# A change to a kernel

A Trainium2 kernel in raw Bass. Each change is traced through the code before it is run; then its result is given, and at the end why.

## The inputs

From the reference program:

~~~python
D_MODEL = 1024
BATCH = 1
SEQ = 1024
DEPTH = 4
F32 = jnp.float32
GRID_W = 64
CTX_LEN = 256
N_MIXERS = 3
N_LAYERS_RWKV = (DEPTH + 2) // 3
N_LAYERS_NA = (DEPTH + 1) // 3
N_LAYERS_S5 = DEPTH // 3
D_INNER = D_MODEL
NORM_EPS = 1e-6
RWKV_HEAD_DIM = 64
RWKV_HEADS = D_INNER // RWKV_HEAD_DIM
RWKV_DECAY_LORA = 64
RWKV_ICLR_LORA = 64
RWKV_GN_EPS = 64e-5
RWKV_N_MIX = 6
NA_HEAD_DIM = 64
NA_HEADS = D_INNER // NA_HEAD_DIM
NA_KH_MAX = 8
NA_KW = 16
S5_GROUP = 16
S5_GROUPS = D_INNER // S5_GROUP
S5_STATE = 64
S5_DT_MIN = 1e-3
S5_DT_MAX = 1e-1
kernel_name = "hybrid_rwkv7_natten_s5_prefix_block"
~~~

The reference program's inputs, by name, type and shape:

~~~text
x: float32 [1, 1024, 1024]
c: float32 [1, 1024]
ctx: float32 [1, 256, 1024]
c_ctx: float32 [1024]
norm_g: float32 [4, 1024]
w_mod: float32 [4, 1024, 3072]
b_mod: float32 [4, 3072]
rwkv_mu: float32 [2, 6, 1024]
rwkv_w_rkvg: float32 [2, 4, 1024, 1024]
rwkv_w0: float32 [2, 2, 1024]
rwkv_w1: float32 [2, 2, 1024, 64]
rwkv_w2: float32 [2, 2, 64, 1024]
rwkv_a0: float32 [2, 2, 1024]
rwkv_a1: float32 [2, 2, 1024, 64]
rwkv_a2: float32 [2, 2, 64, 1024]
rwkv_k_k: float32 [2, 1024]
rwkv_k_a: float32 [2, 1024]
rwkv_r_k: float32 [2, 16, 64]
rwkv_ln_w: float32 [2, 1024]
rwkv_ln_b: float32 [2, 1024]
rwkv_w_out: float32 [2, 1024, 1024]
na_w_in: float32 [1, 1024, 4096]
na_q_g: float32 [1, 64]
na_k_g: float32 [1, 64]
na_rpb: float32 [1, 16, 15, 31]
na_w_out: float32 [1, 1024, 1024]
s5_w_in: float32 [1, 1024, 2048]
s5_lam_re: float32 [1, 2, 64, 64]
s5_lam_im: float32 [1, 2, 64, 64]
s5_log_dt: float32 [1, 2, 64]
s5_b_re: float32 [1, 64, 64, 16]
s5_b_im: float32 [1, 64, 64, 16]
s5_c_re: float32 [1, 64, 16, 64]
s5_c_im: float32 [1, 64, 16, 64]
s5_d: float32 [1, 1024]
s5_w_glu: float32 [1, 1024, 1024]
s5_b_glu: float32 [1, 1024]
s5_w_out: float32 [1, 1024, 1024]
~~~

## The kernel

This version passes the check below. Parts that the changes do not touch are left out, as marked.

~~~python
import numpy as np
import concourse.bass as bass
from concourse import mybir
from contextlib import ExitStack
F32 = mybir.dt.float32
I32 = mybir.dt.int32
ALU = mybir.AluOpType
ACT = mybir.ActivationFunctionType
AXX = mybir.AxisListType.X
D = 1024
P = 128
KT = D // P
NCTX, NLAT = 256, 1024
T = NCTX + NLAT
SEGS = [(0, NCTX), (NCTX, T)]
BANK = 512
CHUNKS = [(0, 512), (512, 1024), (1024, T)]
# ... lines 18 to 20 left out
C = 64
NCH = T // C
W = 128
NPAR = 15
(P_MU, P_W0, P_A0, P_KK, P_KA, P_RK, P_LNW, P_LNB) = (0, 6, 8, 10, 11, 12, 13, 14)
class Arena:
    def __init__(self, tensor, cols):
        self.tensor, self.cols, self.at = tensor, cols, 0
    def take(self, *shape):
        n = int(np.prod(shape))
        assert self.at + n <= self.cols, f"arena: {self.at} + {n} > {self.cols}"
        v = self.tensor[:, self.at:self.at + n]
        self.at += n
        if len(shape) == 2:
            v = v.rearrange("p (a b) -> p a b", b=shape[1])
        if len(shape) == 3:
            v = v.rearrange("p (a b c) -> p a b c", b=shape[1], c=shape[2])
        if len(shape) == 4:
            v = v.rearrange("p (a b c d) -> p a b c d", b=shape[1], c=shape[2], d=shape[3])
        return v
# ... lines 41 to 63 left out
def hold(k, eng):
    eng.sem_inc(k.held, 1)
def flat(v):
    return v.rearrange("p a b -> p (a b)")
def dram_tile(ap, i):
    return ap[bass.ds(i, 1)].rearrange("o p c -> (o p) c")
# ... lines 70 to 79 left out
    k.arena.at = mark
# ... lines 81 to 85 left out
        sem = lambda n, credit=0: es.semaphore(n, credit)
# ... lines 87 to 129 left out
def norm(nc, k, layer, h, src):
    sq = k.arena.take(2, T)
    rstd = k.arena.take(T)
    with Phase(nc) as es:
        sem = lambda n: es.semaphore(n)
# ... lines 135 to 166 left out
        def _(dve):
            dve.wait_ge(mm_done, KT)
            nc.vector.tensor_scalar(rstd, k.psf[:, 0:T], 1.0 / D, EPS, ALU.mult, ALU.add).then_inc(ms_done, 1)
# ... lines 170 to 182 left out
def dense_to_dram(nc, k, h, weights, n_strips, dst, chunked=False):
    strips, stage = k.arena.take(2, KT * P), k.arena.take(2, T)
    with Phase(nc) as es:
        sem = lambda n, credit=0: es.semaphore(n, credit)
# ... lines 187 to 192 left out
        def _(sp):
            with sp.Fori(0, n_strips // 2) as i:
                for u in range(2):
                    sp.wait_ge(mm_done[u], i + 1)
                    sp.dma_start(strips[:, u, :], dram_tile(weights, i * 2 + u)).then_inc(w_in[u], 16)
# ... lines 198 to 205 left out
        def _(act):
            with act.Fori(0, n_strips // 2) as i:
                for u in range(2):
# ... lines 209 to 214 left out
                    nc.scalar.copy(out, in_).then_inc(ev_done[u], 1)
                    act.wait_ge(ev_done[u], i + 2)
                    act.dma_start(dram_tile(dst, i * 2 + u), stage[:, u, :]).then_inc(stored[u], 16)
            for u in range(2):
                act.wait_ge(stored[u], n_strips // 2 * 16 + 16)
def dense_residual(nc, k, layer, o, weights, src, dst, chunked=False):
    strips, stage, xin = k.arena.take(2, KT * P), k.arena.take(2, T), k.arena.take(2, T)
    n = KT // 2
    with Phase(nc) as es:
        sem = lambda n, credit=0: es.semaphore(n, credit)
# ... lines 225 to 231 left out
        def _(sp):
            with sp.Fori(0, n) as i:
                for u in range(2):
                    sp.wait_ge(mm_done[u], i + 1)
                    sp.dma_start(strips[:, u, :], dram_tile(weights, i * 2 + u)).then_inc(w_in[u], 16)
                    sp.wait_ge(ev_done[u], i + 1)
                    sp.dma_start(xin[:, u, :], dram_tile(src, i * 2 + u)).then_inc(x_in[u], 16)
# ... lines 239 to 261 left out
        def _(act):
            with act.Fori(0, n) as i:
                for u in range(2):
                    act.wait_ge(ev_done[u], i + 2)
                    act.dma_start(dram_tile(dst, i * 2 + u), stage[:, u, :]).then_inc(stored[u], 16)
# ... lines 267 to 276 left out
def na_attention(nc, k, o, qkvz):
    take = k.arena.take
# ... lines 279 to 294 left out
    with Phase(nc) as es:
        sem = lambda n, credit=0: es.semaphore(n, credit)
        tile_in, sq_ready, ms_mm, ms_ev, root, normed = (sem(x) for x in
            ("na_tile_in", "na_sq_ready", "na_ms_mm", "na_ms_ev", "na_root", "na_normed"))
        vt_mm, vt_ev, tile_done = sem("na_vt_mm"), sem("na_vt_ev"), sem("na_tile_done", 1)
# ... lines 300 to 305 left out
        def _(sp):
            with sp.Fori(0, KT) as e:
                sp.wait_ge(tile_done, e * 2 + 1)
                for n in range(4):
                    sp.dma_start(raw[:, n, :], dram_tile(qkvz, e + n * KT)).then_inc(tile_in, 16)
                sp.dma_start(bias, dram_tile(k.na_bias, e)).then_inc(tile_in, 16)
        @block.tensor
        def _(pe):
            with pe.Fori(0, KT) as e:
# ... lines 315 to 320 left out
                for n in range(17):
# ... lines 322 to 324 left out
                    if n == 0:
                        pe.wait_ge(tile_in, e * 80 + 80)
                        pe.wait_ge(o_ev, e * NU + 1)
                    nc.tensor.transpose(k.ps[:, 6 + n % 2, 0:P], raw[:, 2, t0:t0 + P], k.ident).then_inc(vt_mm, 1)
# ... lines 329 to 344 left out
                def attend(n):
                    key = units[n][1]
                    vb = value_blocks(key)
                    off = 0 if key is not None else 512
# ... lines 349 to 370 left out
                pe.drain().then_inc(tile_done, 1)
        @block.scalar
        def _(act):
            with act.Fori(0, KT) as e:
                act.wait_ge(tile_in, e * 80 + 80)
# ... lines 376 to 384 left out
                for n in range(17):
                    dst = v_even[:, n, :] if n < 10 else v_odd[:, n - 10, :]
                    act.wait_ge(vt_mm, e * 17 + n + 1)
                    nc.scalar.copy(dst, k.ps[:, 6 + n % 2, 0:P]).then_inc(vt_ev, 1)
                for n in range(NU):
                    key = units[n][1]
                    off = 0 if key is not None else 512
                    act.wait_ge(s_mm, e * NU + n + 1)
                    nc.scalar.mul(s_sb[:, n % 2, 512:768], k.ps[:, 2 * (n % 2) + 1, 0:NCTX], NA_SCALE).then_inc(s_ctx, 1)
# ... lines 394 to 402 left out
                    nc.scalar.copy(pt[:, n % 2, 0:nb], k.psf[:, 4 * BANK:4 * BANK + nb]).then_inc(pt_ev, 1)
        @block.vector
        def _(dve):
            with dve.Fori(0, KT) as e:
                for n, g in enumerate((qg, kg)):
                    dve.wait_ge(ms_mm, e * 2 + n + 1)
                    nc.vector.tensor_scalar(rstd, k.psf[:, 3 * n * BANK:3 * n * BANK + T], 1.0 / 64, EPS,
                                            ALU.mult, ALU.add).then_inc(ms_ev, 1)
# ... lines 411 to 426 left out
                for n in range(NU):
                    key, bcol = units[n][1:]
                    off = 0 if key is not None else 512
                    dve.wait_ge(s_mm, e * NU + n + 1)
                    if key is not None:
                        nc.vector.scalar_tensor_tensor(s_sb[:, n % 2, 0:512], k.ps[:, 2 * (n % 2), :], NA_SCALE,
                                                       bias[:, bcol:bcol + 512], ALU.mult, ALU.add).then_inc(s_ev, 1)
# ... lines 434 to 448 left out
                dve.drain().then_inc(tile_done, 1)
NA_SCALE = 64 ** -0.5
S = 8
# ... lines 452 to 457 left out
def s5_discretise(nc, k, s5):
    take = k.arena.take
    N = 2 * GP
    t = [take(N) for _ in range(12)]
    (lr, li, step, th, y, em, mag, sn, cs, hs, den, tmp) = t
    turns = take(N)
    qr, qi, ar1, ai = (take(N) for _ in range(4))
    V = nc.vector
    with Phase(nc) as es:
        sem = lambda n: es.semaphore(n)
# ... lines 468 to 470 left out
        def _(sp):
            for dst, src in ((lr, "s5_lr"), (li, "s5_li"), (step, "s5_dt"), (flat(s5.br), "s5_br"),
                             (flat(s5.bi), "s5_bi"), (flat(s5.cr), "s5_cr"), (flat(s5.ci), "s5_ci"), (s5.dsk, "s5_dsk")):
                sp.dma_start(dst, k.A[src]).then_inc(par_in, 16)
        @block.scalar
        def _(act):
# ... lines 477 to 481 left out
            nc.scalar.activation(cs, tmp, ACT.Sin).then_inc(waves, 1)
            nc.scalar.activation(hs, th, ACT.Sin, scale=0.5).then_inc(waves, 1)
        @block.vector
        def _(dve):
# ... lines 486 to 514 left out
            V.tensor_scalar(tmp, tmp, lim, -lim, ALU.min, ALU.max).then_inc(angle, 1)
# ... lines 516 to 572 left out
def s5_matrices(nc, k, s5, u_d):
    take = k.arena.take
# ... lines 575 to 581 left out
    V, SC = nc.vector, nc.scalar
    with Phase(nc) as es:
        sem = lambda n, credit=0: es.semaphore(n, credit)
        u_in, zeroed, zero_out = sem("s5_u_in"), sem("s5_zeroed"), sem("s5_zero_out")
        par = [sem(f"s5_pair_par{u}") for u in range(2)]
# ... lines 587 to 598 left out
        def _(sp):
# ... lines 600 to 603 left out
            for d in range(2):
                side = s5.kd[d][:, :, :, d * P:(d + 1) * P]
                sp.dma_start(side.rearrange("q h c l -> (q h c) l").rearrange("(a b) l -> b a l", b=P),
                             zero.unsqueeze(1).to_broadcast([P, GP * 2 * 16 // P, P])).then_inc(zero_out, 16)
            with sp.Fori(0, GP // 2) as i:
                for u in range(2):
                    sp.wait_ge(ca_ready[u], i + 1)
                    sp.dma_start(dram_tile(s5.cad, i * 2 + u), ca[:, u].rearrange("p a b -> p (a b)")).then_inc(ca_out[u], 16)
# ... lines 612 to 625 left out
        def _(dve):
            V.memset(zero, 0.0).then_inc(zeroed, 1)
            with dve.Fori(0, GP // 2) as i:
                for u in range(2):
                    dve.wait_ge(par[u], i + 1)
                    dve.wait_ge(ca_out[u], i * 16 + 16)
                    dve.wait_ge(k_mm[u], i + 1)
                    for d in range(2):
# ... lines 634 to 641 left out
                        t2 = prod2[:, 0, :].rearrange("p (s c) -> p s c", c=16)
# ... lines 643 to 664 left out
                    for d in range(2):
# ... lines 666 to 673 left out
                        t2 = prod2[:, 0, :].rearrange("p (s c) -> p s c", c=16)
# ... lines 675 to 685 left out
        def _(act):
            def pair_parameters(i, u):
# ... lines 688 to 695 left out
                act.drain().then_inc(par[u], 1)
            act.wait_ge(u_in, 16 * S)
            hold(k, act)
            with act.Fori(0, GP // 2) as i:
# ... lines 700 to 705 left out
                for u in range(2):
# ... lines 707 to 714 left out
                    SC.copy(zbt[:, u, :, :].rearrange("p a b -> p (a b)"), k.ps[:, 4 * u + 1, :]).then_inc(zt_ev[u], 1)
# ... lines 716 to 758 left out
def s5_scan(nc, k, s5):
    term = k.arena.take(4, 2 * GP)
    sw = k.arena.take(2, 2 * GP)
    V = nc.vector
    with Phase(nc) as es:
# ... lines 764 to 766 left out
        def _(sp):
            for d in range(2):
                for s in range(S):
                    at = (S - s if d == 0 else S - 1 - s) * 16
                    sp.dma_start(s5.T[16 * s:16 * s + 16, d],
                                 s5.kd[d][:, :, :, at:at + P].rearrange("q h c l -> c (q h) l")).then_inc(t_in, 16)
# ... lines 773 to 787 left out
def s5_outputs(nc, k, s5, yd):
    take = k.arena.take
# ... lines 790 to 793 left out
    V, SC = nc.vector, nc.scalar
    with Phase(nc) as es:
        sem = lambda n, credit=0: es.semaphore(n, credit)
# ... lines 797 to 805 left out
        def _(sp):
            with sp.Fori(0, GP // 2) as i:
                for u in range(2):
                    sp.wait_ge(y_mm[u], i + 1)
                    sp.dma_start(cas[:, u, :], dram_tile(s5.cad, i * 2 + u)).then_inc(ca_in[u], 16)
        @block.vector
        def _(dve):
            with dve.Fori(0, GP // 2) as i:
                for u in range(2):
                    gp = i * 2 + u
                    dve.wait_ge(y_mm[u], i + 1)
                    V.tensor_tensor(tsum[:, u, :], s5.T[:, 0, bass.ds(gp * 2, 2), :].rearrange("p a b -> p (a b)"),
                                    s5.T[:, 1, bass.ds(gp * 2, 2), :].rearrange("p a b -> p (a b)"), ALU.add).then_inc(t_ready[u], 1)
# ... lines 819 to 828 left out
        def _(act):
            with act.Fori(0, GP // 2) as i:
# ... lines 831 to 838 left out
                for u in range(2):
                    act.wait_ge(y_ev[u], i + 2)
                    SC.activation(yst[:, u], yst[:, u], ACT.Gelu_apprx_tanh).then_inc(y_act[u], 1)
                    act.wait_ge(y_act[u], i + 1)
                    act.dma_start(dram_tile(yd, i * 2 + u), yst[:, u].rearrange("p g j -> p (g j)")).then_inc(y_out[u], 16)
# ... lines 844 to 863 left out
def s5_glu(nc, k, y, o, weights, z_d, yd):
    strips_, zt, sg, g = (k.arena.take(2, KT * P), k.arena.take(2, T), k.arena.take(2, T), k.arena.take(2, T))
    V, SC = nc.vector, nc.scalar
    with Phase(nc) as es:
        sem = lambda n, credit=0: es.semaphore(n, credit)
# ... lines 869 to 876 left out
        def _(sp):
# ... lines 878 to 880 left out
            with sp.Fori(0, KT // 2) as i:
                for u in range(2):
                    sp.wait_ge(mm_done[u], i + 1)
                    sp.dma_start(strips_[:, u, :], dram_tile(weights, i * 2 + u)).then_inc(w_in[u], 16)
                    sp.wait_ge(gated[u], i + 1)
                    sp.dma_start(zt[:, u, :], dram_tile(z_d, i * 2 + (KT + u))).then_inc(z_in[u], 16)
# ... lines 887 to 896 left out
        def _(act):
            with act.Fori(0, KT // 2) as i:
                for u in range(2):
# ... lines 900 to 903 left out
                    SC.activation(sg[:, u, :], acc(k, u), ACT.Sigmoid, bias=k.b_glu[:, bass.ds(i * 2 + u, 1)]).then_inc(sig[u], 1)
        @block.vector
        def _(dve):
            dve.wait_ge(y_in, 16 * G)
            with dve.Fori(0, KT // 2) as i:
                for u in range(2):
                    dve.wait_ge(sig[u], i + 2)
                    dst = o[:, bass.ds(i * 2 + u, 1), :].rearrange("p a b -> p (a b)")
# ... lines 912 to 914 left out
                    V.tensor_tensor(dst, zt[:, u, :], sg[:, u, :], ALU.mult).then_inc(gated[u], 1)
def s5_layer(nc, k, l, src, dst):
    A, take = k.A, k.arena.take
# ... lines 918 to 920 left out
    k.arena.at = after_h
    dense_to_dram(nc, k, h, A["s5_w_in"], 16, k.proj, chunked=True)
    k.arena.at = k.mark
# ... lines 924 to 935 left out
    k.arena.at = scratch
# ... lines 937 to 939 left out
    k.arena.at = mid
    s5.T = take(2, G * P).rearrange("p d (g l) -> p d g l", l=P)
    top = k.arena.at
    s5_scan(nc, k, s5)
    k.arena.at = top
    s5_outputs(nc, k, s5, k.yd)
    k.arena.at = k.mark
    y, o = take(KT, T), take(KT, T)
    after = k.arena.at
    s5_glu(nc, k, y, o, A["s5_w_glu"], k.proj, k.yd)
    k.arena.at = after
    dense_residual(nc, k, l, o, A["s5_w_out"], src, dst, chunked=True)
def rwkv_project(nc, k, j, h, hid):
    take = k.arena.take
    dd, xs = take(KT, T), [take(KT, T), take(KT, T)]
    strips_, stage = take(2, KT * P), take(2, T)
    V = nc.vector
    with Phase(nc) as es:
        sem = lambda n, credit=0: es.semaphore("rp_" + n, credit)
# ... lines 959 to 965 left out
        def _(sp):
            with sp.Fori(0, 17) as i:
                for u in range(2):
                    sp.wait_ge(mm_done[u], i + 1)
                    sp.dma_start(strips_[:, u, :], dram_tile(k.A["rw_w"], i * 2 + (34 * j + u))).then_inc(w_in[u], 16)
# ... lines 971 to 1004 left out
        def _(act):
            with act.Fori(0, 16) as i:
                for u in range(2):
                    act.wait_ge(mm_done[u], i + 2)
                    act.wait_ge(stored[u], i * 16 + 16)
                    nc.scalar.copy(stage[:, u, :], acc(k, u)).then_inc(ev_done[u], 1)
                    act.wait_ge(ev_done[u], i + 2)
                    act.dma_start(dram_tile(k.proj, i * 2 + u), stage[:, u, :]).then_inc(stored[u], 16)
# ... lines 1013 to 1018 left out
KK_, R_, KH_, BH_ = range(4)
NW2 = T // (2 * W)
def rwkv_recur(nc, k, j, o, hid):
    take = k.arena.take
    rkvg, kkn, sg, ic = take(4, T), take(T), take(2, T), take(2, T)
    y, t1, t2 = take(T), take(T), take(T)
    w2t, par = take(2, P), take(NPAR)
    TT, KHs, pc = take(2, NCH, C), take(2, NCH, C), take(2, NCH)
    QT = sg
    ops = take(4, 2, 2 * W)
    tmp = t1.rearrange("p (a b) -> p a b", b=2 * W)
    tmq = t2.rearrange("p (a b) -> p a b", b=2 * W)
    lanes = []
    for L in range(2):
        b = Ctx()
        b.V, b.Kt, b.Bt, b.RH = take(P), take(2, P), take(2, P), take(4, P)
        b.X, b.XT, b.NT, b.F, b.X2, b.X2T, b.X4, b.M1, b.M3, b.M4 = (take(4, P) for _ in range(10))
        b.Di, b.Z, b.ZT, b.Z2, b.Z2T, b.Z4T, b.GH = b.X, b.X2, b.X2T, b.X4, b.XT, b.NT, b.M1
        b.bank = [k.ps[:, 4 * L + n, :] for n in range(4)]
        b.pair = [k.ps[:, 4 * L + n:4 * L + n + 2, :].rearrange("p h (q c) -> p h q c", c=P) for n in (0, 2)]
        b.b4 = [v.rearrange("p (u c) -> p u c", u=4) for v in b.bank]
        lanes.append(b)
    stq, Sst = take(2, 4, C), take(2, 2, C)
    V, SC, PE = nc.vector, nc.scalar, nc.tensor
# ... lines 1043 to 1058 stand in the diff
        post_in, post_mm, post_ev, post_sq, post_sig = sem("post_in"), sem("post_mm"), sem("post_ev"), sem("post_sq"), sem("post_sig")
# ... lines 1060 to 1071 stand in the diff
                for n, (a, b) in enumerate(CHUNKS):
                    last = PE.matmul(k.ps[:, 3 * half + n, 0:b - a], k.head_ones, src[:, a:b], start=True, stop=True)
                return last
            def lora(which, s, half):
# ... lines 1076 to 1081 stand in the diff
                    last = PE.matmul(bank[:, u, :], lhsT(u), rhs(u), start=True, stop=True)
                return last
            with pe.Fori(0, KT) as e:
                pe.wait_ge(sq_ready, e + 1)
                head_sums(t1, 0).then_inc(norm_mm, 1)
# ... lines 1087 to 1094 left out
                hold(k, pe)
                with pe.Fori(0, NW2) as w:
                    it = e * NW2 + w
                    def op(L, kind, u):
                        d, hh = units[u]
                        return ops[HP[hh], kind, d, L * W:(L + 1) * W]
                    def transposes(L):
# ... lines 1102 to 1107 stand in the diff
                        PE.transpose(b.bank[0][:, 3 * P:4 * P], ops[:, KH_, 0, L * W:(L + 1) * W], k.ident)
                        PE.transpose(b.bank[1][:, 0:P], ops[:, KH_, 1, L * W:(L + 1) * W], k.ident)
                        for d in range(2):
                            last = PE.transpose(b.bank[1][:, (1 + d) * P:(2 + d) * P], ops[:, BH_, d, L * W:(L + 1) * W], k.ident)
                        last.then_inc(pst[L][0], 1)
# ... lines 1113 to 1121 left out
                    def s2(L):
                        b = lanes[L]
                        pe.wait_ge(ast[L][0], it + 1)
# ... lines 1125 to 1130 left out
                    def s3(L):
                        b = lanes[L]
                        pe.wait_ge(dst[L][1], it + 1)
                        four(b.b4[2], lambda u: b.XT[:, u, :], lambda u: b.X[:, u, :])
                        four(b.b4[3], lambda u: b.X[:, u, :], lambda u: b.XT[:, u, :]).then_inc(pst[L][3], 1)
                    def s4(L):
                        b = lanes[L]
                        pe.wait_ge(dst[L][2], it + 1)
# ... lines 1139 to 1145 left out
                    def s5(L):
                        b = lanes[L]
                        pe.wait_ge(ast[L][1], it + 1)
                        four(b.b4[2], lambda u: b.X2T[:, u, :], lambda u: b.X2[:, u, :])
                        four(b.b4[3], lambda u: b.X2[:, u, :], lambda u: b.F[:, u, :]).then_inc(pst[L][5], 1)
                    def s6(L):
                        b = lanes[L]
                        pe.wait_ge(ast[L][2], it + 1)
                        pe.wait_ge(dst[L][4], it + 1)
                        four(b.b4[3], lambda u: b.X4[:, u, :], lambda u: b.F[:, u, :]).then_inc(pst[L][6], 1)
                    def s7(L):
                        b = lanes[L]
                        pe.wait_ge(dst[L][5], it + 1)
# ... lines 1159 to 1161 left out
                    def s8(L):
                        b = lanes[L]
                        pe.wait_ge(ast[L][3], it + 1)
                        four(b.b4[0], lambda u: b.Di[:, u, :], lambda u: b.NT[:, u, :])
                        four(b.b4[1], lambda u: b.NT[:, u, :], lambda u: b.Di[:, u, :]).then_inc(pst[L][8], 1)
                    def s9(L):
                        b = lanes[L]
                        pe.wait_ge(ast[L][4], it + 1)
# ... lines 1170 to 1172 left out
                    def s10(L):
                        b = lanes[L]
                        pe.wait_ge(ast[L][5], it + 1)
                        four(b.b4[1], lambda u: b.Z2[:, u, :], lambda u: b.Z2T[:, u, :])
                        pe.wait_ge(dst[L][6], it + 1)
                        four(b.b4[2], lambda u: b.Z2T[:, u, :], lambda u: b.F[:, u, :]).then_inc(pst[L][10], 1)
                    def s11(L):
                        b = lanes[L]
                        pe.wait_ge(ast[L][6], it + 1)
                        pe.wait_ge(dst[L][7], it + 1)
                        four(b.b4[3], lambda u: b.Z4T[:, u, :], lambda u: b.F[:, u, :]).then_inc(pst[L][11], 1)
                    def s12(L):
                        b = lanes[L]
                        pe.wait_ge(dst[L][8], it + 1)
                        four(b.b4[0], lambda u: b.F[:, u, :], lambda u: b.RH[:, u, :]).then_inc(pst[L][12], 1)
                    def s13(L):
                        b = lanes[L]
                        pe.wait_ge(ast[L][7], it + 1)
                        pe.wait_ge(dst[L][3], it + 1)
# ... lines 1192 to 1199 left out
                        for c in range(2):
                            cp = HP[c]
                            for u, (d, hh) in enumerate(units):
                                PE.matmul(b.bank[2 + c][HP[hh], d * C:(d + 1) * C], b.GH[cp, u, 0:C], b.Bt[cp, d, HP[hh]],
                                          start=True, stop=True)
                            for u, (d, hh) in enumerate(units):
                                out = b.bank[2 + c][HP[hh], (2 + d) * C:(3 + d) * C]
                                PE.matmul(out, b.Kt[cp, d, HP[hh]], b.V[cp, HP[hh]], start=True, stop=False)
                                last = PE.matmul(out, b.Bt[cp, d, HP[hh]], b.GH[cp, u, C:2 * C], start=False, stop=True)
                        last.then_inc(pst[L][13], 1)
# ... lines 1210 to 1219 stand in the diff
                    it = e * (NCH // 2) + n
                    for p in range(2):
                        pe.wait_ge(step_t[p], it + 1)
                        pe.wait_ge(step_q[p], it + 1)
                        hold(k, pe)
                        pe.wait_ge(s_ev[1 - p], it + (p + 1))
                        pe.wait_ge(y_ev[p], it + 1)
                        hold(k, pe)
                        for hh in range(2):
                            for d in range(2):
                                last = PE.matmul(k.ps[HP[hh], p, d * C:(d + 1) * C], stq[HP[hh], p, 2 * d, :],
                                                 Sst[HP[hh], p, d, :], start=True, stop=True)
                        last.then_inc(s_mm[p], 1)
                        for hh in range(2):
                            for d in range(2):
# ... lines 1235 to 1246 stand in the diff
                act.wait_ge(cum_ready, e * (NW2 + 1) + 1)
                SC.activation(t1, kkn, ACT.Square).then_inc(sq_ready, 1)
                act.wait_ge(norm_mm, e + 1)
                SC.activation(t2, k.psf[:, 0:T], ACT.Sqrt).then_inc(norm_root, 1)
                for n, (dst_, col) in enumerate(((sg[:, 0, :], P_W0), (sg[:, 1, :], P_W0 + 1),
                                                 (ic[:, 0, :], P_A0), (ic[:, 1, :], P_A0 + 1))):
                    act.wait_ge(lora_mm, e * 4 + n + 1)
# ... lines 1254 to 1267 stand in the diff
                            last = SC.copy(out, in_)
                        last.then_inc(ast[L][stage], 1)
                    def c0(L):
                        b = lanes[L]
# ... lines 1272 to 1276 left out
                    def c1(L):
                        b = lanes[L]
                        copies(L, 1, 3, [(flat(b.X2), b.bank[2]), (flat(b.X2T), b.bank[3])])
                    def c2(L):
                        b = lanes[L]
                        act.wait_ge(dst[L][3], it + 1)
# ... lines 1283 to 1295 left out
                    def c7(L):
                        act.wait_ge(pst[L][12], it + 1)
                        SC.mul(flat(lanes[L].GH), lanes[L].bank[0], -1.0).then_inc(ast[L][7], 1)
                    def c8(L):
# ... lines 1300 to 1313 stand in the diff
                        act.drain().then_inc(step_q[p], 1)
                with act.Fori(0, NCTX // C // 2) as n:
                    step_copies(n, NCTX // C - 1)
                with act.Fori(NCTX // C // 2, NCH // 2) as n:
# ... lines 1318 to 1325 stand in the diff
        def _(pool):
            with pool.Fori(0, KT) as e:
                def step_copies(n, last_of):
# ... lines 1329 to 1335 stand in the diff
                        pool.drain().then_inc(step_t[p], 1)
                with pool.Fori(0, NCTX // C // 2) as n:
                    step_copies(n, NCTX // C - 1)
                with pool.Fori(NCTX // C // 2, NCH // 2) as n:
                    step_copies(n, NCH + NCTX // C - 1)
# ... lines 1341 to 1347 stand in the diff
                dve.drain()
                V.reciprocal(t2, t2)
                dve.drain()
                V.tensor_tensor(kkn, kkn, t2, ALU.mult)
# ... lines 1352 to 1394 stand in the diff
                    def d1(L):
                        b = lanes[L]
                        dve.wait_ge(pst[L][1], it + 1)
                        hold(k, dve)
# ... lines 1399 to 1402 left out
                        V.tensor_tensor(b.F, b.XT, k.ident.unsqueeze(1).to_broadcast([P, 4, P]), ALU.add).then_inc(dst[L][1], 1)
                    def d2(L):
# ... lines 1405 to 1409 left out
                        dve.drain().then_inc(dst[L][2], 1)
                    def d3(L):
                        b = lanes[L]
                        dve.wait_ge(pst[L][4], it + 1)
                        hold(k, dve)
                        masked(b.M4, b.pair[0][:, :, 0:2, :], k.m_i)
                        dve.drain().then_inc(dst[L][3], 1)
                    def addf(L, stage, after, bank, op=ALU.add):
                        b = lanes[L]
                        dve.wait_ge(pst[L][after], it + 1)
                        V.tensor_tensor(b.F, b.F, b.b4[bank], op).then_inc(dst[L][stage], 1)
# ... lines 1421 to 1430 stand in the diff
                            V.tensor_tensor(TT[:, :, bass.ds(ch, 1), :].rearrange("p d a c -> p d (a c)"), v[:, 0:2, :],
                                            k.eye2.unsqueeze(1).to_broadcast([P, 2, C]), ALU.add)
# ... lines 1433 to 1443 stand in the diff
                    for p in range(2):
                        cf, cb = n * 2 + p, n * (-2) + (last_of - p)
                        dve.wait_ge(s_mm[p], it + 2)
                        dve.wait_ge(y_mm[1 - p], it + (p + 1))
                        hold(k, dve)
                        for d, ch in ((0, cf), (1, cb)):
                            V.scalar_tensor_tensor(Sst[:, 1 - p, d, :], k.ps[:, p, d * C:(d + 1) * C], pc[:, d, bass.ds(ch, 1)],
                                                   KHs[:, d, bass.ds(ch, 1), :].rearrange("p a c -> p (a c)"), ALU.mult, ALU.add)
                        dve.drain().then_inc(s_ev[p], 1)
                        dve.wait_ge(y_mm[p], it + 2)
                        hold(k, dve)
                        for d, ch in ((0, cf), (1, cb)):
                            yc = y[:, bass.ds(ch * C, C)]
                            V.tensor_tensor(yc, yc, k.ps[:, 2 + p, d * C:(d + 1) * C], ALU.add)
                            dve.drain()
                        dve.nop().then_inc(y_ev[p], 1)
                with dve.Fori(0, NCTX // C // 2) as n:
                    steps(n, NCTX // C - 1)
# ... lines 1462 to 1471 stand in the diff
                V.tensor_tensor(g_, g_, ic[:, 0, :], ALU.mult)
# ... lines 1473 to 1485 stand in the diff
    j = l // 3
    k.mu = take(2 * 6 * KT)
    k.m_x, k.m_xt, k.m_nt, k.m_s, k.m_i = (take(2, P) for _ in range(5))
    k.seq_mask, k.eye2 = take(2 * W), take(C)
    masks = [(flat(v), k.A["m_" + n]) for n, v in
             (("x", k.m_x), ("xt", k.m_xt), ("nt", k.m_nt), ("s", k.m_s), ("i", k.m_i))]
    load_constants(nc, masks + [(k.mu, k.A["mu"]), (k.seq_mask, k.A["seq_mask"]), (k.eye2, k.A["eye2"])])
    h, hid = take(KT, T), take(2, T)
    top = k.arena.at
    norm(nc, k, l, h, src)
    k.arena.at = top
    rwkv_project(nc, k, j, h, hid)
    k.arena.at = top
    rwkv_recur(nc, k, j, h, hid)
    k.arena.at = top
    dense_residual(nc, k, l, h, k.A["rw_w_out"][j * KT:(j + 1) * KT], src, dst)
def program(nc, A, out, layers, depth):
    k = Ctx()
    k.depth, k.n_mod = depth, depth * 24
    with ExitStack() as es:
# ... lines 1506 to 1508 left out
        k.ps = es.enter_context(nc.psum_tensor("ps", [P, 8, BANK], F32))
        k.held = es.enter_context(nc.semaphore("waits_held"))
        k.psf = k.ps[:, :, :].rearrange("p a b -> p (a b)")
        take = k.arena.take
        k.ident, k.ones, k.head_ones = take(P), take(P), take(P)
        k.mod, k.b_mod, k.norm_g = take(k.n_mod, 2), take(k.n_mod), take(depth * KT)
        k.na_g, k.b_glu = take(2), take(KT)
        k.A = A
# ... lines 1517 to 1520 left out
        xres = [nc.dram_tensor(f"xres{i}", (KT, P, T), F32, kind="Internal").ap() for i in range(depth)]
        proj = nc.dram_tensor("proj", (32, P, T), F32, kind="Internal").ap()
        k.proj = proj
# ... lines 1524 to 1530 left out
        for l in layers:
            k.arena.at = mark
            dst = out if l == layers[-1] else xres[l]
# ... lines 1534 to 1553 left out
def layout(inp):
    I = {n: np.asarray(v) for n, v in inp.items()}
    A = {}
# ... lines 1557 to 1585 left out
    A["rw_par"] = np.stack(per_tile, -1).reshape(2 * KT, P, NPAR)
# ... lines 1587 to 1594 left out
    A["seq_mask"] = np.tile((np.arange(2 * W) % C != 0).astype(np.float32), (P, 1))
# ... lines 1596 to 1607 left out
def kernel(**inputs):
# ... lines 1609 to 1612 left out
    A = {n: nc.dram_tensor(n, a.shape, F32, kind="ExternalInput").ap() for n, a in arrays.items()}
# ... lines 1614 to 1618 left out
~~~

## The check

Each version is built for the chip and then run in the instruction-level simulator with its race detector on. The run must end, and the outputs must be finite and agree with the reference within bounds. A version can fail by a data race, a semaphore race, a deadlock, NaN or inf, wrong values, a read of memory that it has not written, or a refusal by the build. The simulator fills memory that was never written with NaN and refuses most reads of bytes that still belong to an earlier tile.

## Change 1, to the kernel above

~~~diff
--- before.py
+++ after.py
@@ -1043,16 +1043,18 @@
     r_, k_, v_, g_ = (rkvg[:, n, :] for n in range(4))
     units = [(d, hh) for d in range(2) for hh in range(2)]
     HP = [slice(0, 64), slice(64, 128)]
-    v_win = take(2 * W)
+    v_win, rq, gn = take(2 * W), take(2, 2 * W), take(2)
     with Phase(nc) as es:
         sem = lambda n, credit=0: es.semaphore("rw_" + n, credit)
-        tile_in, tile_done = sem("tile_in"), sem("tile_done", 1)
+        tile_in, vg_in = sem("k_r_in"), sem("v_g_in")
+        rk_free, tile_done = sem("k_r_free"), sem("tile_done", 1)
+        rq_ready = sem("rq_ready")
         sq_ready, norm_mm, norm_root, kk_ready = sem("sq_ready"), sem("norm_mm"), sem("norm_root"), sem("kk_ready")
         lora_mm, lora_ev = sem("lora_mm"), sem("lora_ev")
         cum_ready, decays, ops_ready = sem("cum_ready"), sem("decays"), sem("ops_ready")
         pst = [[sem(f"pe{s}_{L}") for s in range(14)] for L in range(2)]
-        ast = [[sem(f"act{s}_{L}") for s in range(9)] for L in range(2)]
-        dst = [[sem(f"dve{s}_{L}") for s in range(10)] for L in range(2)]
+        ast = [[sem(f"act{s}_{L}", s // 8) for s in range(9)] for L in range(2)]
+        dst = [[sem(f"dve{s}_{L}", s // 9) for s in range(10)] for L in range(2)]
         step_q, step_t = [sem(f"step_q{p}") for p in range(2)], [sem(f"step_t{p}") for p in range(2)]
         s_mm, s_ev, y_mm, y_ev = ([sem(f"{n}{p}", 1) for p in range(2)] for n in ("s_mm", "s_ev", "y_mm", "y_ev"))
         start_ev = sem("state_zeroed")
@@ -1060,12 +1062,21 @@
         block = es.block()
         @block.sync
         def _(sp):
-            with sp.Fori(0, KT) as e:
+            def first_loads(e, off):
+                for n in (1, 0):
+                    sp.dma_start(rkvg[:, n, :], dram_tile(k.proj, e + (n * KT + off))).then_inc(tile_in, 16)
+                sp.dma_start(w2t, dram_tile(k.A["rw_w2"], e + (KT * j + off)).rearrange("p (a b) -> p a b", b=P)).then_inc(tile_in, 16)
+                sp.dma_start(par, dram_tile(k.A["rw_par"], e + (KT * j + off))).then_inc(tile_in, 16)
+            def last_loads(e):
                 sp.wait_ge(tile_done, e + 1)
-                for n in range(4):
-                    sp.dma_start(rkvg[:, n, :], dram_tile(k.proj, e + n * KT)).then_inc(tile_in, 16)
-                sp.dma_start(w2t, dram_tile(k.A["rw_w2"], e + KT * j).rearrange("p (a b) -> p a b", b=P)).then_inc(tile_in, 16)
-                sp.dma_start(par, dram_tile(k.A["rw_par"], e + KT * j)).then_inc(tile_in, 16)
+                for n in (2, 3):
+                    sp.dma_start(rkvg[:, n, :], dram_tile(k.proj, e + n * KT)).then_inc(vg_in, 16)
+            first_loads(0, 0)
+            with sp.Fori(0, KT - 1) as e:
+                last_loads(e)
+                sp.wait_ge(rk_free, e + 1)
+                first_loads(e, 1)
+            last_loads(KT - 1)
         @block.tensor
         def _(pe):
             def head_sums(src, half):
@@ -1076,6 +1087,10 @@
                 for n, (a, b) in enumerate(CHUNKS):
                     last = PE.matmul(k.ps[:, 3 * half + n, 0:b - a], w2t[HP[s], which, :], hid[HP[s], which, a:b],
                                      start=True, stop=True)
+                return last
+            def bonus_sums():
+                for n, (a, b) in enumerate(CHUNKS):
+                    last = PE.matmul(k.ps[:, 4 + n, 0:b - a], k.head_ones, t2[:, a:b], start=True, stop=True)
                 return last
             def four(bank, lhsT, rhs):
                 for u in range(4):
@@ -1102,6 +1117,8 @@
                         b = lanes[L]
                         if L == 0:
                             pe.wait_ge(ops_ready, it + 1)
+                        pe.wait_ge(dst[L][9], it + 1)
+                        pe.wait_ge(ast[L][8], it + 1)
                         PE.transpose(b.bank[0][:, 0:P], v_win[:, L * W:(L + 1) * W], k.ident)
                         for d in range(2):
                             PE.transpose(b.bank[0][:, (1 + d) * P:(2 + d) * P], ops[:, KK_, d, L * W:(L + 1) * W], k.ident)
@@ -1210,10 +1227,12 @@
                     for stage in (transposes, s1, s2, s3, s4, s5, s6, s7, s8, s9, s10, s11, s12, s13):
                         for L in range(2):
                             stage(L)
-                    for L in range(2):
-                        pe.wait_ge(dst[L][9], it + 1)
-                        pe.wait_ge(ast[L][8], it + 1)
-                    hold(k, pe)
+                for L in range(2):
+                    pe.wait_ge(dst[L][9], (e + 1) * NW2 + 1)
+                    pe.wait_ge(ast[L][8], (e + 1) * NW2 + 1)
+                hold(k, pe)
+                pe.wait_ge(post_in, e * 3 + 1)
+                bonus_sums().then_inc(post_mm, 1)
                 pe.wait_ge(start_ev, e + 1)
                 hold(k, pe)
                 with pe.Fori(0, NCH // 2) as n:
@@ -1235,12 +1254,11 @@
                                 last = PE.matmul(k.ps[HP[hh], 2 + p, d * C:(d + 1) * C], Sst[HP[hh], p, d, :],
                                                  stq[HP[hh], p, 2 * d + 1, :], start=True, stop=True)
                         last.then_inc(y_mm[p], 1)
-                pe.wait_ge(post_in, e * 3 + 1)
+                pe.wait_ge(post_in, e * 3 + 2)
                 head_sums(y, 0).then_inc(post_mm, 1)
                 pe.wait_ge(post_sq, e + 1)
+                pe.wait_ge(post_ev, e * 3 + 2)
                 head_sums(t1, 1).then_inc(post_mm, 1)
-                pe.wait_ge(post_in, e * 3 + 2)
-                head_sums(t2, 0).then_inc(post_mm, 1)
         @block.scalar
         def _(act):
             with act.Fori(0, KT) as e:
@@ -1254,14 +1272,16 @@
                     half = 1 - n % 2
                     SC.activation(dst_, k.psf[:, 3 * half * BANK:3 * half * BANK + T], ACT.Sigmoid,
                                   bias=par[:, col:col + 1]).then_inc(lora_ev, 1)
-                with act.Fori(0, NW2) as w:
-                    it = e * NW2 + w
-                    act.wait_ge(cum_ready, e * (NW2 + 1) + w + 2)
+                def decay(w, off):
+                    act.drain()
+                    act.wait_ge(cum_ready, e * (NW2 + 1) + w + (off + 2))
                     for d in range(2):
                         SC.activation(ops[:, R_, d, :], tmp[:, d, :], ACT.Exp, scale=-DECAY)
                         SC.activation(ops[:, KH_, d, :], tmp[:, d, :], ACT.Exp, scale=DECAY)
                         SC.activation(ops[:, KK_, d, :], tmp[:, 2 + d, :], ACT.Exp, scale=-DECAY)
                     act.drain().then_inc(decays, 1)
+                def window(w, more):
+                    it = e * NW2 + w
                     def copies(L, stage, after, pairs):
                         act.wait_ge(pst[L][after], it + 1)
                         for out, in_ in pairs:
@@ -1300,14 +1320,25 @@
                         act.wait_ge(pst[L][13], it + 1)
                         hold(k, act)
                         SC.copy(y[:, bass.ds(w * 2 * W + L * W, W)], lanes[L].bank[0][:, 0:P]).then_inc(ast[L][8], 1)
+                    def keep_r():
+                        act.wait_ge(dst[1][9], it + 1)
+                        SC.copy(rq, ops[:, R_, :, :]).then_inc(rq_ready, 1)
                     for c in (c0, c1, c2, c3, c4, c5, c6, c7, c8):
                         for L in range(2):
                             c(L)
+                        if c is c1:
+                            keep_r()
+                        if c is c2 and more:
+                            decay(w, 1)
+                decay(0, 0)
+                with act.Fori(0, NW2 - 1) as w:
+                    window(w, True)
+                window(NW2 - 1, False)
                 def step_copies(n, last_of):
                     for p in range(2):
                         it = e * (NCH // 2) + n
                         act.wait_ge(y_mm[p], it + 1)
-                        act.wait_ge(dst[1][9], (e + 1) * NW2)
+                        act.wait_ge(dst[1][9], (e + 1) * NW2 + 1)
                         hold(k, act)
                         SC.copy(stq[:, p, 1, :], QT[:, 0, bass.ds(n * 2 * C + p * C, C)])
                         SC.copy(stq[:, p, 3, :], QT[:, 1, bass.ds(n * (-2 * C) + (last_of - p) * C, C)])
@@ -1318,8 +1349,9 @@
                     step_copies(n, NCH + NCTX // C - 1)
                 act.wait_ge(post_ev, e * 3 + 1)
                 SC.activation(t1, y, ACT.Square).then_inc(post_sq, 1)
-                act.wait_ge(post_ev, e * 3 + 2)
+                act.wait_ge(post_ev, e * 3 + 3)
                 SC.activation(kkn, kkn, ACT.Sqrt)
+                act.wait_ge(vg_in, e * 32 + 32)
                 SC.activation(ic[:, 0, :], g_, ACT.Sigmoid)
                 act.drain().then_inc(post_sig, 1)
         @block.gpsimd
@@ -1329,7 +1361,7 @@
                     for p in range(2):
                         it = e * (NCH // 2) + n
                         pool.wait_ge(s_mm[p], it + 1)
-                        pool.wait_ge(dst[1][9], (e + 1) * NW2)
+                        pool.wait_ge(dst[1][9], (e + 1) * NW2 + 1)
                         hold(k, pool)
                         nc.gpsimd.tensor_copy(stq[:, p, 0, :], TT[:, 0, bass.ds(n * 2 + p, 1), :].rearrange("p a b -> p (a b)"))
                         nc.gpsimd.tensor_copy(stq[:, p, 2, :], TT[:, 1, bass.ds(n * (-2) + (last_of - p), 1), :].rearrange("p a b -> p (a b)"))
@@ -1341,7 +1373,7 @@
         @block.vector
         def _(dve):
             with dve.Fori(0, KT) as e:
-                dve.wait_ge(tile_in, e * 96 + 96)
+                dve.wait_ge(tile_in, e * 64 + 64)
                 V.tensor_scalar(kkn, k_, par[:, P_KK:P_KK + 1], None, ALU.mult).then_inc(cum_ready, 1)
                 dve.wait_ge(norm_root, e + 1)
                 V.tensor_scalar(t2, t2, 1e-12, None, ALU.max)
@@ -1352,43 +1384,53 @@
                 dve.drain()
                 dve.wait_ge(lora_ev, e * 4 + 4)
                 hold(k, dve)
-                with dve.Fori(0, NW2) as w:
+                def prepare(w, off):
+                    def at(v):
+                        return v[:, bass.ds(w * (2 * W) + off * 2 * W, 2 * W)]
+                    sgw = [at(sg[:, d, :]) for d in range(2)]
+                    icw = [at(ic[:, d, :]) for d in range(2)]
+                    def sums():
+                        V.tensor_tensor_scan(tmp[:, 0, :], k.seq_mask, sgw[0], 0.0, ALU.mult, ALU.add)
+                        V.tensor_tensor_scan(tmp[:, 1, :], k.seq_mask, sgw[1], 0.0, ALU.mult, ALU.add)
+                        V.tensor_copy(v_win, at(v_))
+                        dve.drain()
+                    def before():
+                        V.tensor_tensor(tmp[:, 2, :], tmp[:, 0, :], sgw[0], ALU.subtract)
+                        left = tmp[:, 1, :].rearrange("p (c t) -> p c t", t=C)
+                        V.tensor_tensor(tmp[:, 3, :].rearrange("p (c t) -> p c t", t=C),
+                                        left[:, :, C - 1:C].to_broadcast([P, 2 * W // C, C]), left, ALU.subtract)
+                        dve.drain()
+                        V.tensor_tensor(tmp[:, 1, :], tmp[:, 3, :], sgw[1], ALU.add)
+                        dve.drain().then_inc(cum_ready, 1)
+                    def keys():
+                        for d in range(2):
+                            V.tensor_scalar(tmq[:, d, :], icw[d], -1.0, par[:, P_KA:P_KA + 1], ALU.add, ALU.mult)
+                            V.tensor_tensor(tmq[:, 2 + d, :], at(kkn), icw[d], ALU.mult)
+                        dve.drain()
+                    def more_keys():
+                        for d in range(2):
+                            V.scalar_tensor_tensor(tmq[:, d, :], tmq[:, d, :], 1.0, at(k_), ALU.add, ALU.mult)
+                        dve.drain()
+                    def ends():
+                        dve.wait_ge(decays, e * NW2 + w + (off + 1))
+                        hold(k, dve)
+                        for c in range(4):
+                            cc = w * 4 + (off * 4 + c)
+                            V.tensor_copy(pc[:, 0, bass.ds(cc, 1)], ops[:, R_, 0, (c + 1) * C - 1:(c + 1) * C])
+                            V.tensor_copy(pc[:, 1, bass.ds(cc, 1)], ops[:, R_, 1, c * C:c * C + 1])
+                        for d in range(2):
+                            V.tensor_tensor(ops[:, BH_, d, :], ops[:, KH_, d, :], tmq[:, 2 + d, :], ALU.mult)
+                        dve.drain()
+                    def others():
+                        for d in range(2):
+                            V.tensor_tensor(ops[:, R_, d, :], ops[:, R_, d, :], at(r_), ALU.mult)
+                            V.tensor_tensor(ops[:, KH_, d, :], ops[:, KH_, d, :], tmq[:, d, :], ALU.mult)
+                            V.tensor_tensor(ops[:, KK_, d, :], ops[:, KK_, d, :], at(kkn), ALU.mult)
+                        dve.drain().then_inc(ops_ready, 1)
+                    return sums, before, keys, more_keys, ends, others
+                def window(w, more):
                     it = e * NW2 + w
-                    win = lambda v: v[:, bass.ds(w * 2 * W, 2 * W)]
-                    sgw = [sg[:, d, bass.ds(w * 2 * W, 2 * W)] for d in range(2)]
-                    icw = [ic[:, d, bass.ds(w * 2 * W, 2 * W)] for d in range(2)]
-                    V.tensor_tensor_scan(tmp[:, 0, :], k.seq_mask, sgw[0], 0.0, ALU.mult, ALU.add)
-                    V.tensor_tensor_scan(tmp[:, 1, :], k.seq_mask, sgw[1], 0.0, ALU.mult, ALU.add)
-                    V.tensor_copy(v_win, win(v_))
-                    dve.drain()
-                    V.tensor_tensor(tmp[:, 2, :], tmp[:, 0, :], sgw[0], ALU.subtract)
-                    left = tmp[:, 1, :].rearrange("p (c t) -> p c t", t=C)
-                    V.tensor_tensor(tmp[:, 3, :].rearrange("p (c t) -> p c t", t=C),
-                                    left[:, :, C - 1:C].to_broadcast([P, 2 * W // C, C]), left, ALU.subtract)
-                    dve.drain()
-                    V.tensor_tensor(tmp[:, 1, :], tmp[:, 3, :], sgw[1], ALU.add)
-                    dve.drain().then_inc(cum_ready, 1)
-                    for d in range(2):
-                        V.tensor_scalar(tmq[:, d, :], icw[d], -1.0, par[:, P_KA:P_KA + 1], ALU.add, ALU.mult)
-                        V.tensor_tensor(tmq[:, 2 + d, :], win(kkn), icw[d], ALU.mult)
-                    dve.drain()
-                    for d in range(2):
-                        V.scalar_tensor_tensor(tmq[:, d, :], tmq[:, d, :], 1.0, win(k_), ALU.add, ALU.mult)
-                    dve.drain()
-                    dve.wait_ge(decays, it + 1)
-                    hold(k, dve)
-                    for c in range(4):
-                        cc = w * 4 + c
-                        V.tensor_copy(pc[:, 0, bass.ds(cc, 1)], ops[:, R_, 0, (c + 1) * C - 1:(c + 1) * C])
-                        V.tensor_copy(pc[:, 1, bass.ds(cc, 1)], ops[:, R_, 1, c * C:c * C + 1])
-                    for d in range(2):
-                        V.tensor_tensor(ops[:, BH_, d, :], ops[:, KH_, d, :], tmq[:, 2 + d, :], ALU.mult)
-                    dve.drain()
-                    for d in range(2):
-                        V.tensor_tensor(ops[:, R_, d, :], ops[:, R_, d, :], win(r_), ALU.mult)
-                        V.tensor_tensor(ops[:, KH_, d, :], ops[:, KH_, d, :], tmq[:, d, :], ALU.mult)
-                        V.tensor_tensor(ops[:, KK_, d, :], ops[:, KK_, d, :], win(kkn), ALU.mult)
-                    dve.drain().then_inc(ops_ready, 1)
+                    parts = prepare(w, 1) if more else ()
                     def masked(out, in_, mask):
                         V.tensor_tensor(out.rearrange("p (d h) c -> p h d c", d=2), in_,
                                         mask.unsqueeze(1).to_broadcast([P, 2, 2, P]), ALU.mult)
@@ -1421,10 +1463,11 @@
                     def d9(L):
                         b = lanes[L]
                         dve.wait_ge(pst[L][13], it + 1)
+                        dve.wait_ge(rq_ready, it + 1)
                         hold(k, dve)
                         wc = w * 2 * W + L * W
                         V.tensor_tensor(QT[:, :, bass.ds(wc, W)], b.bank[1][:, 0:2 * P].rearrange("p (d c) -> p d c", d=2),
-                                        ops[:, R_, :, L * W:(L + 1) * W], ALU.add)
+                                        rq[:, :, L * W:(L + 1) * W], ALU.add)
                         for c in range(2):
                             ch = w * 4 + (L * 2 + c)
                             v = b.bank[2 + c].rearrange("p (q c) -> p q c", c=C)
@@ -1433,11 +1476,24 @@
                             V.tensor_tensor(KHs[:, :, bass.ds(ch, 1), :].rearrange("p d a c -> p d (a c)"), v[:, 2:4, :],
                                             pc[:, :, bass.ds(ch, 1)].to_broadcast([P, 2, C]), ALU.mult)
                         dve.drain().then_inc(dst[L][9], 1)
-                    for f in (d1, d2, d3, lambda L: addf(L, 4, 5, 3), lambda L: addf(L, 5, 6, 3),
+                    stages = (d1, d2, d3, lambda L: addf(L, 4, 5, 3), lambda L: addf(L, 5, 6, 3),
                               lambda L: addf(L, 6, 9, 0, ALU.subtract), lambda L: addf(L, 7, 10, 2),
-                              lambda L: addf(L, 8, 11, 3), d9):
+                              lambda L: addf(L, 8, 11, 3), d9)
+                    for n, f in enumerate(stages):
                         for L in range(2):
                             f(L)
+                        if more and 1 <= n <= 6:
+                            parts[n - 1]()
+                dve.wait_ge(vg_in, e * 32 + 32)
+                hold(k, dve)
+                for part in prepare(0, 0):
+                    part()
+                with dve.Fori(0, NW2 - 1) as w:
+                    window(w, True)
+                window(NW2 - 1, False)
+                V.scalar_tensor_tensor(t2, r_, par[:, P_RK:P_RK + 1], k_, ALU.mult, ALU.mult).then_inc(post_in, 1)
+                V.tensor_copy(gn, par[:, P_LNW:P_LNB + 1])
+                dve.drain().then_inc(rk_free, 1)
                 V.memset(Sst[:, 0, :, :], 0.0).then_inc(start_ev, 1)
                 def steps(n, last_of):
                     it = e * (NCH // 2) + n
@@ -1462,10 +1518,10 @@
                 with dve.Fori(NCTX // C // 2, NCH // 2) as n:
                     steps(n, NCH + NCTX // C - 1)
                 dve.drain().then_inc(post_in, 1)
-                dve.wait_ge(post_mm, e * 3 + 1)
+                dve.wait_ge(post_mm, e * 3 + 2)
                 V.scalar_tensor_tensor(y, k.psf[:, 0:T], -1.0 / 64, y, ALU.mult, ALU.add).then_inc(post_ev, 1)
-                V.scalar_tensor_tensor(t2, r_, par[:, P_RK:P_RK + 1], k_, ALU.mult, ALU.mult).then_inc(post_in, 1)
-                dve.wait_ge(post_mm, e * 3 + 2)
+                V.tensor_tensor(v_, k.psf[:, 4 * BANK:4 * BANK + T], v_, ALU.mult).then_inc(post_ev, 1)
+                dve.wait_ge(post_mm, e * 3 + 3)
                 V.tensor_scalar(kkn, k.psf[:, 3 * BANK:3 * BANK + T], 1.0 / 64, GN_EPS, ALU.mult, ALU.add).then_inc(post_ev, 1)
                 dve.wait_ge(post_sig, e + 1)
                 V.reciprocal(kkn, kkn)
@@ -1473,13 +1529,11 @@
                 dve.drain()
                 V.tensor_tensor(y, y, kkn, ALU.mult)
                 dve.drain()
-                V.tensor_scalar(y, y, par[:, P_LNW:P_LNW + 1], par[:, P_LNB:P_LNB + 1], ALU.mult, ALU.add)
-                dve.wait_ge(post_mm, e * 3 + 3)
-                V.tensor_tensor(v_, k.psf[:, 0:T], v_, ALU.mult).then_inc(post_ev, 1)
+                V.tensor_scalar(y, y, gn[:, 0:1], gn[:, 1:2], ALU.mult, ALU.add)
                 dve.drain()
                 V.tensor_tensor(y, y, v_, ALU.add)
                 dve.drain()
-                V.tensor_tensor(o[:, bass.ds(e, 1), :].rearrange("p a b -> p (a b)"), y, g_, ALU.mult).then_inc(post_in, 1)
+                V.tensor_tensor(o[:, bass.ds(e, 1), :].rearrange("p a b -> p (a b)"), y, g_, ALU.mult)
                 dve.drain().then_inc(tile_done, 1)
 def rwkv_layer(nc, k, l, src, dst):
     take = k.arena.take
~~~

### Trace

1. The diff, in order.
 - Setup: takes `rq` (2×256) and `gn` (2); adds `vg_in`, `rk_free`, `rq_ready`; gives `ast[L][8]` and `dst[L][9]` a credit of 1.
 - sync: r, k, w2t, par load on `tile_in` (64 per tile); v, g on `vg_in` (32 per tile).
 - tensor: `bonus_sums` into banks 4 to 6; lane waits move into `transposes` and after the window loop; post waits renumbered.
 - scalar: `decay(w, off)` runs one window ahead, after c2; `keep_r` copies R into `rq`; post waits change.
 - gpsimd: the `dst[1][9]` wait gains 1.
 - vector: preparation splits into six parts interleaved with stages; d9 reads `rq`; the bonus product moves before the steps; the post chain is reordered, and the last `post_in` increment is dropped.

2. Space. Words per partition from the printed takes: constants 3·128 + 192 + 96 + 32 + 2 + 8 = 714. The layer: mu 96, masks 1280, seq_mask 256, eye2 64, making 1696; h and hid 12800. Recurrence: 12·1280 = 15360; w2t and par 271; TT, KHs, pc 5160; ops 2048; lanes 2·6272 = 12544; stq and Sst 768; v_win 256; rq and gn 514, making 36921. The sum is 52131 words, 208524 bytes, against about 208 KiB usable per the Trainium skill's SBUF page. That leaves about 4,300 bytes. The arena's column count is in left-out lines, so only this bound can be set down. Three more semaphores bring the printed set to about 100 in this phase, below the 256 on the core, of which some are reserved.

3. Loads. Can the early k/r load for tile 1 overwrite something in use? `rk_free` follows `dve.drain()` after the `t2` product and the `gn` copy. DVE reads of `k_`, `r_`, `par` are finished by then. PE reads w2t in the loras and ACT reads par in the sigmoids; DVE has passed `dve.wait_ge(lora_ev, e * 4 + 4)`. The later scale and bias use `gn`. `tile_in` reaches 64 at e=0 and 128 at e=1, matching `e * 64 + 64`. v and g wait for `tile_done >= e + 1` with credit 1, and DVE and ACT wait for `vg_in >= e * 32 + 32`. Closed.

4. Window pipeline. NW2 = 5. `cum_ready` gets 1 + 5 = 6 per tile. At e=0 `decay(0,0)` waits for 2, and `decay(w,1)` waits for w+3: 3 at w=0, 5 at w=2, 6 at w=3. At e=1 the first is 8, which is 6+1+1. `decays` gets 5 per tile, and `ends` waits for e·5+w+off+1. Both agree.

5. Can the ACT decay for window w+1 overwrite `ops` while window w needs it? It runs after c2 for both lanes, which waits for `dst[L][3] >= it+1`, itself after `pst[L][4]`, so PE stages through s4 are complete. Stage s5 and later print no use of `ops` in their shown matmuls; some bodies are left out. DVE's d9 now reads `rq`. `keep_r` runs after c1, ahead of the decay, and `act.drain()` opens `decay`. `rq` is rewritten only after `dst[1][9] >= it+1`, which with credit 1 is the previous window's d9. The waits close this.

6. Does the interleaving form a cycle within a window? DVE runs `sums` after d2 and `before` after d3 (giving `cum_ready`). ACT's decay after c2 needs d3 and that `cum_ready`. DVE's `ends` after stage index 5 needs `decays`. ACT has no later dependency in front of its decay. No cycle. `tmp` is rewritten by `sums` only after the earlier `decays` was waited for. `v_win` is rewritten after d2, when the transposes are complete. `QT` aliases `sg`, but d9 writes window w while window w+1 has been read earlier or is disjoint.

7. Lane reuse. `transposes` waits for `dst[L][9] >= it+1`, the previous window given the credit. After the loop PE waits for `(e + 1) * NW2 + 1` = 6 at e=0: five increments plus the credit. Banks 4 to 6 are then free for the bonus sums. The step loop uses banks 0 to 3. `head_sums(t1, 1)` writes banks 3 to 5, after `post_ev >= e * 3 + 2`, which comes after DVE has read the bonus from banks 4 to 6. Closed.

8. Post-phase counts, per tile.
 - `post_mm`: bonus, y sums, t1 sums: 3. DVE waits for e·3+2 and e·3+3. Agrees.
 - `post_ev`: y, `v_`, kkn: 3. ACT waits for e·3+1 and e·3+3; PE for e·3+2. Agrees.
 - `post_in`: `V.scalar_tensor_tensor(t2, r_, ...).then_inc(post_in, 1)` gives 1; `dve.drain().then_inc(post_in, 1)` after the steps gives 1. The old third one, on the write to `o`, is gone: its new line ends `..., y, g_, ALU.mult)`. The total is 2.
 The waits are `pe.wait_ge(post_in, e * 3 + 1)` and `pe.wait_ge(post_in, e * 3 + 2)`, a stride of 3.

9. Does anything make up the third increment? The old text had three printed increments (steps drain, t2 product, `o` write), matching its stride of 3, and the diff adds none elsewhere. `post_in = sem("post_in")` has no credit. A hidden fourth in the left-out lines would have drifted against the old stride.

10. By hand. e=0: the t2 product makes `post_in` 1 and PE's wait for 1 passes. The steps run, the drain makes it 2, and PE's wait for 2 passes. The tile ends with `post_in` = 2. e=1: the t2 product makes it 3. PE, before its step loop, waits for 1·3+1 = 4. The only next increment is DVE's drain after the step loops.

11. Can DVE reach that drain? At e=1 the step index starts at NCH/2 = 10. DVE waits for `s_mm[0] >= it + 2` = 12. `s_mm[0]` holds credit 1 plus 10 increments from tile 0, which is 11. The twelfth comes from PE's `last.then_inc(s_mm[p], 1)`, behind PE's blocked wait. PE needs DVE's drain, and DVE needs PE's step matmul. The cycle holds on every schedule. ACT and Pool can only make the first step copies.

12. Reached? The loops run KT = 8 tiles in an RWKV layer, so e=1 is always entered. No fault was found in tile 0 that would be met before.

13. Ranking: the `post_in` stride of 3 against two increments per tile is certain, in the second tile. SBUF space is close but fits the hardware bound. The window pipeline and the early loads close on their waits. The forecast is a hang in which PE waits for `post_in >= 4` with the value at 3, and DVE waits for `s_mm[0] >= 12` with the value at 11.

Verdict before the run: it deadlocks (chance of passing: 3 in 100).

### Result

The version deadlocked.

~~~text
DeadlockException: Deadlock detected!
simulate(): machine quiescent with 17 timeline(s) still parked — deadlock:
  Core 0: PE waits for DVE, DVE waits for PE.
  The program has branches, so an instruction said to be still to come may never run.
  Core 0: PE is stuck at I-1396 (Matmult, kernel.py:1093): rw_post_in (Sem234) is 3 and must be >= 4. DVE I-2426 (TensorScalarPtr, kernel.py:1494) adds 1 on each pass of its loop, and DVE is stuck in that loop at I-2443; 1 more instruction would add to it.
  Core 0: DVE is stuck at I-2443 (RegisterAlu): rw_s_mm0 (Sem225) is 11 and must be >= 12. PE I-1421 (Matmult, kernel.py:1249) adds 1 on each pass of its loop, and PE is stuck in that loop at I-1396.
  Core 0: SP is stuck at I-10109 (FusedRegOps, just before kernel.py:1073): rw_tile_done (Sem144) is 2 and must be >= 3. DVE I-2723 (Drain, just after kernel.py:1536) adds 1 on each pass of its loop, and DVE is stuck in that loop at I-2443.
  Core 0: ACT is stuck at I-10129 (FusedRegOps, just before kernel.py:1343): rw_y_mm0 (Sem229) is 11 and must be >= 12. PE I-1425 (Matmult, kernel.py:1254) adds 1 on each pass of its loop, and PE is stuck in that loop at I-1396.
  Core 0: PL is stuck at I-10143 (FusedRegOps, just before kernel.py:1366): rw_s_mm0 (Sem225) is 11 and must be >= 12. PE I
~~~

## Trying a fix

Steps 8 to 11 found it. PE's line shows `rw_post_in` at 3 needing 4, and DVE's shows `rw_s_mm0` at 11 needing 12. Both `post_in` waits need stride 2; restoring the dropped increment would only signal an event that no longer has a reader.

~~~diff
--- before.py
+++ after.py
@@ -1232,5 +1232,5 @@
                     pe.wait_ge(ast[L][8], (e + 1) * NW2 + 1)
                 hold(k, pe)
-                pe.wait_ge(post_in, e * 3 + 1)
+                pe.wait_ge(post_in, e * 2 + 1)
                 bonus_sums().then_inc(post_mm, 1)
                 pe.wait_ge(start_ev, e + 1)
@@ -1255,5 +1255,5 @@
                                                  stq[HP[hh], p, 2 * d + 1, :], start=True, stop=True)
                         last.then_inc(y_mm[p], 1)
-                pe.wait_ge(post_in, e * 3 + 2)
+                pe.wait_ge(post_in, e * 2 + 2)
                 head_sums(y, 0).then_inc(post_mm, 1)
                 pe.wait_ge(post_sq, e + 1)
~~~

At e=1 the waits become 3 and 4, met by the `t2` product and the drain after the steps; e=7 needs 15 and 16, also met. The next tile's increment follows DVE's `post_mm` waits, hence PE's second wait, so no semaphore race is expected. `post_mm` and `post_ev` still gain three per tile. Space is unchanged. The remaining risk is a fault after the second tile's steps, or wrong values compared only at the end. Chance of passing: 91 in 100.

The patched version passed the check.

The run confirms that stride 2 on both `post_in` waits clears the deadlock and that no second fault stops the check; the patched version was not run on a chip. The patch cures the fault and gives up nothing. Neither hunk was tested alone. One phrase of the try is false, "no longer has a reader": before the change too, the third increment had no wait of its own. Restoring it on the write to `o` would do more than signal: it would match the stride of 3 again (not run), so stride 2 is not the only way to mend the count.

## Why change 1 failed

The deciding rule, that a wait's stride must equal the increments per trip where the loop does not reset the semaphore, comes from the code. Before the change, three increments per tile matched the stride of 3. Changing only the first wait would leave the second asking for 5 in the second tile (not run). The Trainium skill's page on debugging hangs names unsatisfiable semaphore waits as a cause, so a chip would hang too (not run).

The trace in hindsight. Steps 8 to 11 decided it, and their recount holds. The space sum also recounts to 52131 words, 208524 bytes, leaving about 4,300.

Step 2 rested on a hardware bound because the arena's column count is left out, and step 5 on stage bodies that are partly left out. The patched version has the same takes and pipeline and differs only in the two waits, so in the simulator it settles the doubts about space, the early `k`/`r` loads, the `ops` reuse and banks 4 to 6. It says nothing of the chip.

To carry over. When a change moves or drops an increment on a semaphore whose waits use a per-trip stride, recount the increments of one whole trip and evaluate each wait in the second trip, since the first can pass with a wrong stride.
